# Two-layer transformer block with attention, convolution and gated feed-forward on 544 tokens

A Trainium2 kernel in Tile, and a series of changes to it. Each change is traced through the code, then its result is given.

Each layer runs input projections, a convolution branch, attention, a mix stage and a gated feed-forward stage over two halves of 272 tokens. Every `dense` product splits its operands into a rounded high part and a low part and sums three matmuls in one PSUM bank; most gate and up columns use seven products of combined half-blocks instead of eight. Most weights arrive on the SP queue in two `raw` slots, are split by ACT and DVE into three `wp` slots or into 17 shared slots of tag `b`, and `feed`, `loaded`, `tick()` and `claim` decide when. SP, Pool and PE run in code order, and ACT and DVE do so inside `manual_schedule`. Tile adds the waits between engines and gives each tile a slot at its first write.

## The inputs

The reference program's inputs, by name, type and shape:

~~~text
x_prompt: float32 [1, 512, 1024]
x_sample: float32 [1, 32, 1024]
state_conv: float32 [2, 1, 2, 1024]
cache_ckv: float32 [2, 1, 512, 256]
cache_krope: float32 [2, 1, 512, 32]
w_in: float32 [2, 1024, 5792]
norm_attn_pre: float32 [2, 1024]
norm_attn_post: float32 [2, 1024]
norm_q: float32 [2, 384]
norm_kv: float32 [2, 256]
w_uq: float32 [2, 384, 1536]
w_ukv: float32 [2, 256, 2048]
conv_w: float32 [2, 3, 1024]
w_conv_out: float32 [2, 1024, 1024]
w_attn_out: float32 [2, 1024, 1024]
w_merge: float32 [2, 1024, 1024]
norm_ffn_pre: float32 [2, 1024]
norm_ffn_post: float32 [2, 1024]
w_gate_up: float32 [2, 1024, 5632]
w_down: float32 [2, 2816, 1024]
~~~

## The kernel

This version passes the check below. Parts that the changes do not touch are left out, as marked.

~~~python
from contextlib import ExitStack
import concourse.bass as bass
import concourse.tile as tile
from concourse import mybir
from concourse._compat import with_exitstack
F32 = mybir.dt.float32
F32R = mybir.dt.float32r
I32 = mybir.dt.int32
AF = mybir.ActivationFunctionType
ALU = mybir.AluOpType
AX = mybir.AxisListType
P = 128
NL = 2
T = 544
TH = 272
NP = 512
NS = 32
PB = NP - TH
NC = 8
FFC = 22
EPS = 1e-6
QSCALE2 = 96.0
GO = {"attn_pre": 0, "attn_post": 8, "ffn_pre": 16, "ffn_post": 24, "q": 32, "kv": 35, "conv": 37}
NG = 61
VEC = {mybir.EngineType.DVE, mybir.EngineType.Activation}
TB3 = (0, 128, 144)
SHUF = [(i + 16) % 32 for i in range(32)]
# ... lines 28 to 52 left out
):
    nc = tc.nc
    pe, dve, act, pool = nc.tensor, nc.vector, nc.scalar, nc.gpsimd
    const = ctx.enter_context(tc.tile_pool(name="const", bufs=1))
    rawp = ctx.enter_context(tc.tile_pool(name="rawp", bufs=1))
    wp = ctx.enter_context(tc.tile_pool(name="wp", bufs=1))
    bp = ctx.enter_context(tc.tile_pool(name="bp", bufs=17))
    tp = ctx.enter_context(tc.tile_pool(name="tp", bufs=6))
    sp = ctx.enter_context(tc.tile_pool(name="sp", bufs=6))
    psp = ctx.enter_context(tc.tile_pool(name="psp", bufs=1, space=bass.MemoryType.PSUM))
    dramp = ctx.enter_context(tc.tile_pool(name="dramp", bufs=1, space=bass.MemoryType.DRAM))
    uid = [0]
    def nm(s):
        uid[0] += 1
        return f"{s}_{uid[0]}"
    def blk(shape, dt=F32, s="b"):
        return bp.tile(shape, dt, tag="b", name=nm(s))
    def tmp(shape, dt=F32, s="t"):
        return tp.tile(shape, dt, tag="t", name=nm(s))
    def small(shape, dt=F32, s="s"):
        return sp.tile(shape, dt, tag="s", name=nm(s))
    def tiny(shape, s="y"):
        return sp.tile(shape, F32, tag="y", name=nm(s), bufs=16)
    wide = [False]
    turn = [0]
    cnt = {}
    def ring(key, n):
        cnt[key] = cnt.get(key, -1) + 1
        return f"{key}{cnt[key] % n}"
    def bank(tag):
        t = ring(tag, {"d": 3, "s": 2, "t": 2, "v": 1}[tag])
        return psp.tile([P, 512], F32, tag=t, name=nm("ps_" + t))
    def psd(n=512):
        tag = "d"
        if wide[0]:
            tag = "dstdstd"[turn[0] % 7]
            turn[0] += 1
        return bank(tag)[:, :n]
    def f32(ap):
        return ap.bitcast(F32)
    ident = const.tile([P, P], F32, name="ident")
    ones = const.tile([P, P], F32, name="ones")
    cosT = const.tile([P, T], F32, name="cosT")
    sinT = const.tile([P, T], F32, name="sinT")
    gn = const.tile([P, NL, NG], F32, name="gn")
    histt = const.tile([P, NL, NC, 2], F32, name="histt")
# ... lines 99 to 101 left out
    x_mid = [dramp.tile([2, P, NC, TH], F32, name=f"x_mid{l}") for l in range(NL)]
    x_end = dramp.tile([2, P, NC, TH], F32, name="x_end")
    def g(l, key, c):
        return gn[:, l, GO[key] + c : GO[key] + c + 1]
    def split(hi, lo, src, eng_hi=None):
        act.copy(hi, src)
        dve.tensor_sub(lo, src, f32(hi))
    def raw_tile(spare=False):
        return blk([P, 1024], F32, "raw") if spare else rawp.tile([P, 1024], F32, tag=ring("raw", 2), name=nm("raw"))
    def w_tile(big):
        return blk([P, 2, 1024], F32R, "w") if big else wp.tile([P, 2, 1024], F32R, tag=ring("w", 3), name=nm("w"))
    def prep(src, width, big=False, spare=False):
        raw, w = raw_tile(spare), w_tile(big)
        nc.sync.dma_start(raw[:, :width], src)
        split(w[:, 0, :width], w[:, 1, :width], raw[:, :width])
        return w
    pre = {}
    def fetch(key, *args):
        if key not in pre:
            pre[key] = prep(*args)
    def take(key, *args):
        return pre.pop(key) if key in pre else prep(*args)
    feed, loaded, free, now = [], [], [0], [0]
    def load_next():
        key, src, width, gate = feed.pop(0)
        raw = raw_tile()
        nc.sync.dma_start(raw[:, :width], src)
        loaded.append((key, raw, width, gate, now[0]))
    def split_next():
        key, raw, width, gate, _ = loaded.pop(0)
        w = w_tile(gate is not None)
        split(w[:, 0, :width], w[:, 1, :width], raw[:, :width])
        pre[key] = w
        if gate is None:
            free[0] -= 1
    def tick():
        now[0] += 1
        if loaded and loaded[0][4] <= now[0] - 2 and (loaded[0][3]() if loaded[0][3] is not None else free[0] > 0):
            split_next()
        if feed and len(loaded) < 2:
            load_next()
    def claim(key):
        while key not in pre:
            if not loaded:
                load_next()
            split_next()
        return pre.pop(key)
    def mm3(ps, whi, wlo, xhi, xlo, first, last):
        pe.matmul(ps, lhsT=wlo, rhs=xhi, start=first, stop=False)
        pe.matmul(ps, lhsT=whi, rhs=xlo, start=False, stop=False)
        pe.matmul(ps, lhsT=whi, rhs=xhi, start=False, stop=last)
    def dense(ps, w, rhs, nk, off=0, k0=0, first=True, last=True):
        for k in range(nk):
            o = off + k * P
            mm3(ps, w[:, 0, o : o + P], w[:, 1, o : o + P], rhs[0][:, k0 + k, :], rhs[1][:, k0 + k, :],
                first and k == 0, last and k == nk - 1)
            if chains and (k % 4 == 3 or k == nk - 1):
                step()
    chains = []
    def step():
        with tc.high_priority(offset=100):
            for ch in list(chains):
                if next(ch, 0) == 0:
                    chains.remove(ch)
    def drain():
        while chains:
            step()
    class Acc:
        def __init__(self):
            self.t = None
            self.q = []
        def square(self, src):
            sq = small([P, TH], s="sq")
            act.activation(sq, src, AF.Square)
            self.q.append(sq)
        def merge(self):
            sq = self.q.pop(0)
            if self.t is None:
                self.t = sq
            else:
                n = small([P, TH], s="acc")
                dve.tensor_add(n, self.t, sq)
                self.t = n
        def add(self, src):
            self.square(src)
            self.merge()
    def rsqrt_cols(accs):
        n = 3 * len(accs)
        ps = psd(n)
        v = tiny([P, 12], "v")[:, :n]
# ... lines 192 to 206 left out
        dve.scalar_tensor_tensor(y, t, 0.5625, y, op0=ALU.add, op1=ALU.mult)
        return [y[:, 3 * i : 3 * i + 3] for i in range(len(accs))]
    def bcast(y, tag="v"):
        ps = bank(tag)[:, :TH]
        for b, o in enumerate(TB3):
            pe.transpose(ps[:, o : o + P], y[:, b : b + 1].to_broadcast([P, P]), ident)
        return ps
    FS = 1.0 / (NC * P)
    def stages(n, *fs):
        for t in range(n + len(fs) - 1):
            for d, f in enumerate(fs):
                if 0 <= t - d < n:
                    f(t - d)
    NW = NC // 2
    def pair(t, c):
        return t[:, 2 * c : 2 * c + 2, :]
    def wide_r(r):
        return r.unsqueeze(1).to_broadcast([P, 2, TH])
    class Acc2:
        def __init__(self):
            self.q = []
            self.w = None
            self.t = None
        def square(self, src):
            sq = tmp([P, 2, TH], s="sqw")
            act.activation(sq, src, AF.Square)
            self.q.append(sq)
        def merge(self):
            sq = self.q.pop(0)
            if self.w is None:
                self.w = sq
            else:
                dve.tensor_add(self.w, self.w, sq)
        def fold(self):
            self.t = small([P, TH], s="acc")
            dve.tensor_add(self.t, self.w[:, 0, :], self.w[:, 1, :])
    def norm_split(l, key, src, r):
        hi = blk([P, NC, TH], F32R, "hh")
        lo = blk([P, NC, TH], F32R, "hl")
        t = {}
        def scale(c):
            t[c] = tmp([P, 2, TH], s="hf")
            dve.tensor_mul(t[c], pair(src, c), wide_r(r))
            for e in range(2):
                act.mul(hi[:, 2 * c + e, :], t[c][:, e, :], g(l, key, 2 * c + e))
        def low(c):
            for e in range(2):
                cc = 2 * c + e
                dve.scalar_tensor_tensor(lo[:, cc, :], t[c][:, e, :], g(l, key, cc), f32(hi[:, cc, :]),
                                         op0=ALU.mult, op1=ALU.subtract)
        stages(NW, scale, low)
        return hi, lo
    def post_chain(pre_l, pre_key, m, acc, xb, x_dst, gaps, hf, full=None, raw=None, scales=None, keep=None):
        def pause(i):
            for _ in range(gaps[i]):
                yield
# ... lines 263 to 266 left out
        acc2 = Acc2()
        if raw is not None:
            hi = blk([P, NC, TH], F32R, "gh")
            lo = blk([P, NC, TH], F32R, "gl")
        def scale(c):
            dve.tensor_mul(pair(m, c), pair(m, c), wide_r(r))
        def resid(c):
            dve.tensor_add(pair(xb, c), pair(m, c), pair(xb, c))
            (nc.scalar if pre_key is None else nc.gpsimd).dma_start(pair(x_dst, c), pair(xb, c))
            if pre_key is None:
                return
            if raw is not None:
                for k in (2 * c, 2 * c + 1):
                    act.mul(hi[:, k, :], xb[:, k, :], g(pre_l, pre_key, k))
            else:
                acc2.square(pair(xb, c))
        def low(c):
            for k in (2 * c, 2 * c + 1):
                dve.scalar_tensor_tensor(lo[:, k, :], xb[:, k, :], g(pre_l, pre_key, k), f32(hi[:, k, :]),
                                         op0=ALU.mult, op1=ALU.subtract)
            acc2.square(pair(xb, c))
        if pre_key is None:
            stages(NW, scale, resid)
            return
        fs = (scale, resid) + (() if raw is None else (low,)) + (lambda c: acc2.merge(),)
        for t in range(NW + len(fs) - 1):
            for i, f in enumerate(fs):
                if 0 <= t - i < NW:
                    f(t - i)
            yield from pause(4)
        acc2.fold()
        if raw is not None:
            raw[hf] = hi, lo
        yield from pause(2)
        d = rsqrt_cols([(acc2, FS, EPS)])[0]
        yield from pause(3)
        r = bcast(d)
        if raw is not None:
            if keep is not None:
                keep[hf] = xb
            t, r = r, scales[0][:, hf, :]
            act.copy(r, t)
            scales[1].add(hf)
            yield from pause(5)
        if full is not None:
            full[hf] = norm_split(pre_l, pre_key, xb, r)
    class P1Src:
        def __init__(self, a, b):
            self.s = a, b
        def __contains__(self, hf):
            return hf in self.s[hf]
        def __getitem__(self, hf):
            return self.s[hf][hf]
    def first_chain(hf, raw, rr, full):
        xb = blk([P, NC, TH], F32, "x0")
        hi = blk([P, NC, TH], F32R, "gh")
        lo = blk([P, NC, TH], F32R, "gl")
        raw[hf] = hi, lo
        acc = Acc2()
        def load(q):
            nc.sync.dma_start(pair(xb, q), pair(x0[hf], q))
        def scale(q):
            for c in (2 * q, 2 * q + 1):
                act.mul(hi[:, c, :], xb[:, c, :], g(0, "attn_pre", c))
                dve.scalar_tensor_tensor(lo[:, c, :], xb[:, c, :], g(0, "attn_pre", c), f32(hi[:, c, :]),
                                         op0=ALU.mult, op1=ALU.subtract)
# ... lines 333 to 346 left out
    def rope_apply(xr):
        sh = tmp([P, T], s="sh")
        dve.stream_shuffle(sh, xr, SHUF)
        dve.tensor_mul(sh, sh, sinT)
        dve.tensor_mul(xr, xr, cosT)
        dve.tensor_add(xr, xr, sh)
# ... lines 353 to 356 left out
    with tc.manual_schedule(engines=VEC):
        raw, w = raw_tile(True), w_tile(False)
        for q in range(NW):
            s = slice(256 * q, 256 * q + 256)
            load_a(q)
            nc.sync.dma_start(raw[:, s], w_in[0, 0, :, s])
            scale_a(q)
            split(w[:, 0, s], w[:, 1, s], raw[:, s])
        pre[("in", 0, 0)] = w
        fetch(("in", 0, 1), w_in[0, 1], 1024, False, True)
        next(norm_a)
        fetch(("in", 0, 2), w_in[0, 2], 1024)
# ... lines 369 to 372 left out
    H = (0, 2, 3, 4, 6, 9, 10, 12, 14)
    F = (3, 3, 0, 2, 0)
    GM = ((1, 3, 8, 9, 0, 0), (7, 2, 10, 6, 0, 0))
    GD = ((1, 3, 5, 3, 0, 0), (2, 3, 7, 4, 1, 4))
    for l in range(NL):
        wide[0] = True
        def win_tiles(ms, run=1, src=None):
            src = h if src is None else src
            ms = list(ms)
            for a in range(0, len(ms), run):
                ws = {}
                for hf in range(2):
                    for m in ms[a : a + run]:
                        if m not in ws:
                            ws[m] = claim(("in", l, m)) if run > 1 and l > 0 else take(("in", l, m), w_in[l, m], 1024)
                        while hf not in src:
# ... lines 389 to 392 left out
        def gate_u(ue, cs, hf, ps):
            if hf == 0:
                dve.tensor_mul(ue[:, 2 : 2 + TH], cs[0], ps)
            else:
                dve.tensor_mul(ue[:, 2 + TH : 2 + NP], cs[1][:, :PB], ps[:, :PB])
                dve.tensor_mul(ue[:, NP + 4 :], cs[1][:, PB:], ps[:, PB:])
# ... lines 399 to 424 left out
        def qk_norms(hf):
            qk[hf], qk[2 + hf] = rsqrt_cols([(acck[hf], 1.0 / 256, EPS), (accq[hf], QSCALE2 / 384, EPS * QSCALE2)])
        if l == 0:
            pend = []
            def evict(n):
                for _ in range(n):
                    p1_evict(*pend.pop(0))
# ... lines 432 to 447 left out
            def w3(m):
                if m == 5:
                    nc.sync.dma_start(cosT, rope[0])
                    nc.sync.dma_start(sinT, rope[1])
                fetch(("in", 0, m), w_in[0, m], 1024, True, m in (4, 5))
# ... lines 453 to 483 left out
        qsn = const.tile([P, 8, 64], F32, tag="qsn", name=nm("qsn"))
        pool.memset(qsn, 0.0)
        z = [blk([P, NC, TH], F32, "z") for _ in range(2)]
        ncv = const.tile([P, NC, 4], F32, name=f"ncv{l}")
        def conv_units():
            for i in range(NC):
# ... lines 490 to 504 left out
                L = NP + NS + 2
# ... lines 506 to 519 left out
        def gate_units():
            for hf in range(2):
                tg[hf] = blk([P, NC, TH], F32, "tg")
            for m in range(NC):
                wg = prep(w_in[l, 30 + m], 1024)
                for hf in range(2):
                    ps = psd(TH)
                    dense(ps, wg, h[hf], NC)
                    act.copy(tg[hf][:, m, :], ps)
                    yield
        def chain_units():
            yield from conv_units()
            yield from gate_units()
        du = chain_units()
        def fill(n=1):
            for _ in range(n):
                next(du, None)
# ... lines 537 to 562 left out
        cns = const.tile([NS, 2, 256], F32R, tag="cns", name=nm("cns"))
# ... lines 564 to 574 left out
        TB = {(0, 1): (0, 0), (0, 0): (0, 256), (1, 0): (1, 0), (1, 1): (1, 256), (1, 2): (2, 256), (1, 3): (2, 0)}
        vs = {}
        def attn_group(r):
            wa = prep(w_a[l, r, :, 0:384], 384)
            xr = tmp([P, T], s="xr")
            for hf in range(2):
                ps = psd(TH)
                dense(ps, wa, qn[hf], 3)
                act.copy(xr[:, hf * TH : (hf + 1) * TH], ps)
            rope_apply(xr)
            split(rh, rl, xr[:, :NP])
            for i in range(4):
                s = slice(32 * i, 32 * i + 32)
                split(qbd[s, 0, r, s], qbd[s, 1, r, s], xr[s, NP:])
# ... lines 589 to 618 left out
        def prep_q(j):
            for hf in range(2):
                ps = psd(TH)
                dense(ps, wbs[j], qn[hf], 3)
                n = TH if hf == 0 else PB
                for i in range(2):
                    s = slice(64 * i, 64 * i + 64)
                    split(slot[i][s, 0, hf * TH : hf * TH + n], slot[i][s, 1, hf * TH : hf * TH + n], ps[s, :n])
                    if hf == 1:
                        act.copy(qsn[s, j, 32 * i : 32 * i + 32], ps[s, PB:])
        probs = {}
        last_exp = [None]
        def attn_s(k, qt):
            sl = slot[k % 2]
            n = (256, 256, 384, 512)[qt]
            nk = (qt + 1) * P
            ps = bank("s")
            q = slice(qt * P, qt * P + P)
            mm3(ps[:, :n], sl[:, 0, q], sl[:, 1, q], sl[:, 2, :n], sl[:, 3, :n], True, True)
            mx = tiny([P, 1])
            dve.tensor_reduce(mx, ps[:, :nk], axis=AX.X, op=ALU.max, negate=True)
# ... lines 640 to 646 left out
        TP = (((1, 1, 1), (2, 0, 0), (3, 1, 0)),
              ((0, 2, 0), (1, 3, 0), (2, 2, 1), (3, 3, 1)),
              ((1, 3, 3), (2, 2, 2), (3, 3, 2)))
        def attn_t(b):
            pt = bank("t")
            for o, qt, kt in TP[b]:
                pe.transpose(pt[:, o * P : o * P + P], probs[qt][:, kt * P : kt * P + P], ident)
            o = 0 if b == 1 else P
            split(pth[:, b, o:], ptl[:, b, o:], pt[:, o:])
        def attn_pv(k):
# ... lines 657 to 660 left out
            for qp in range(2):
                nkt = 2 + 2 * qp
                for kt in range(nkt):
                    b, o = TB[(qp, kt)]
                    both = v[:, kt, a : a + 2, :]
                    out = pv[:, qp * 256 : qp * 256 + 256]
                    pe.matmul(out, lhsT=both, rhs=ptl[:, b, o : o + 256], start=kt == 0, stop=False)
                    pe.matmul(out, lhsT=both, rhs=pth[:, b, o : o + 256], start=False, stop=kt == nkt - 1)
            s, low = slice(64 * i, 64 * i + 64), slice(64 - 64 * i, P - 64 * i)
            rest = tmp([P, NP], s="rest")
# ... lines 671 to 680 left out
        for k in range(16):
# ... lines 682 to 690 left out
            attn_t(0)
            if k % 4 == 0 and k > 0:
                attn_v(k // 4)
            if k % 2 == 1 and k < 15:
                prep_k(k // 2 + 1)
            if k % 4 == 2 and k < 14:
                attn_group(k // 4 + 1)
            fill()
            attn_t(1)
            attn_t(2)
            if k % 2 == 1 and k < 15:
                prep_q(k // 2 + 1)
            if k in H:
# ... lines 704 to 708 left out
        for src, dst in ((ckv_t, ct[:, :, :, :NP]), (ckv_n, cn)):
            raw = rawp.tile([P, 1024], F32, tag=ring("raw", 2), name=nm("raw"))
            nc.sync.dma_start(raw, src[l])
            rr = raw.rearrange("p (a b) -> p a b", a=2 if src is ckv_t else 4)
            split(dst[:, 0], dst[:, 1], rr)
        act.copy(ct[:, :, :, NP:], f32(c[:, :, :, NP:]))
        qcs, prs, ptss = {}, {}, {}
        def smp_q(hh):
            uk = rawp.tile([P, 4, 256], F32, tag=ring("raw", 2), name=nm("uk"))
            nc.sync.dma_start(uk, w_ukt[l, hh])
            qc = blk([P, 2, 2, 256], F32R, "qc")
            for m in range(2):
                ps = psd(256)
                for j in range(4):
                    pe.matmul(ps[:, j * 64 : j * 64 + 64], lhsT=uk[:, j, m * P : m * P + P],
                              rhs=qsn[:, 4 * hh + j, :], start=True, stop=True)
                split(qc[:, 0, m, :], qc[:, 1, m, :], ps)
            qcs[hh] = qc
        def smp_s(hh, gi):
# ... lines 728 to 731 left out
            for n0 in (0, TH):
                ps = bank("s")[:, :TH]
                ns = slice(n0, n0 + TH)
                for k in range(2):
                    mm3(ps, qc[:, 0, k, gg], qc[:, 1, k, gg], ct[:, 0, k, ns], ct[:, 1, k, ns], k == 0, False)
                mm3(ps, qbd[:, 0, 2 * hh + gi], qbd[:, 1, 2 * hh + gi], krs[:, 0, ns], krs[:, 1, ns], False, True)
                mx = tiny([P, 1])
                dve.tensor_reduce(mx, ps, axis=AX.X, op=ALU.max, negate=True)
# ... lines 740 to 768 left out
        def smp_c(hh):
            pts, pte = ptss[hh]
            cx = tmp([P, 2, 256], s="cx")
            for m in range(2):
                ps = psd(256)
                mo = slice(m * P, m * P + P)
                for kt in range(4):
                    mm3(ps, cn[:, 0, kt, mo], cn[:, 1, kt, mo], pts[:, 0, kt, :], pts[:, 1, kt, :], kt == 0, False)
                mm3(ps, cns[:, 0, mo], cns[:, 1, mo], pte[:, 0, :], pte[:, 1, :], False, True)
                act.copy(cx[:, m, :], ps)
            cxs[hh] = cx
        def smp_v(hh):
            uv = rawp.tile([P, 2, 512], F32, tag=ring("raw", 2), name=nm("uv"))
            nc.sync.dma_start(uv, w_uv[l, hh])
            ps = psd(256)
            for j in range(4):
                for m in range(2):
                    pe.matmul(ps[:, j * 64 : j * 64 + 64], lhsT=uv[:, m, j * P : j * P + P],
                              rhs=cxs[hh][:, m, j * 64 : j * 64 + 64], start=m == 0, stop=m == 1)
            p4 = ps.rearrange("p (j i q) -> p j i q", j=4, i=2)
            for i in range(2):
                s = slice(64 * i, 64 * i + 64)
                act.copy(at[1][s, 4 * hh : 4 * hh + 4, PB:], p4[s, :, i, :])
        def expand(src, dst):
            for hf in range(2):
                hi = blk([P, NC, TH], F32R, "xh")
                lo = blk([P, NC, TH], F32R, "xl")
                for q in range(4):
                    s = slice(2 * q, 2 * q + 2)
                    split(hi[:, s, :], lo[:, s, :], src[hf][:, s, :])
                dst.append((hi, lo))
# ... lines 800 to 831 left out
        for m in range(NC):
            wo = prep(w_mix[l, m], 1024)
            for hf in range(2):
                ps = psd(TH)
                dense(ps, wo, zz[hf], NC)
                dve.tensor_mul(tg[hf][:, m, :], tg[hf][:, m, :], ps)
        mxb = [(blk([P, NC, TH], F32R, "mh"), blk([P, NC, TH], F32R, "ml")) for _ in range(2)]
        for m in range(NC):
            wg = prep(w_in[l, 38 + m], 1024)
            sg = [None, None]
            for hf in range(2):
                ps = psd(TH)
                dense(ps, wg, h[hf], NC)
                sg[hf] = small([P, TH], s="sg")
                act.activation(sg[hf], ps, AF.Sigmoid)
            wo = prep(w_mix[l, 8 + m], 1024)
            for hf in range(2):
                ps = psd(TH)
                dense(ps, wo, aa[hf], NC)
                dve.tensor_mul(sg[hf], sg[hf], ps)
                dve.tensor_add(sg[hf], sg[hf], tg[hf][:, m, :])
                split(mxb[hf][0][:, m, :], mxb[hf][1][:, m, :], sg[hf])
        def tail(units, key, widths, rhs, l, post_key, pre_l, pre_key, x_src, x_dst, gaps, outs, before=None):
            mres = [blk([P, NC, TH], F32, "m") for _ in range(2)]
            accs = [Acc(), Acc()]
            ws = {}
            left = [NC, NC]
            for n, (m, hf) in enumerate(units):
                left[hf] -= 1
                ps = psd(TH)
                if before is not None:
                    before(m, hf)
                for pi, wdt in enumerate(widths):
                    if (m, pi) not in ws:
                        ws[(m, pi)] = claim((key, m, pi))
                    dense(ps, ws[(m, pi)], rhs(hf, pi), wdt // P, first=pi == 0, last=pi == len(widths) - 1)
                    if (m, 1 - hf) not in units[n + 1 :] or (m, hf) == (5, 0) and len(widths) > 1:
                        del ws[(m, pi)]
                        if key == "mg" and m < 3 or key == "dn" and m != 6:
                            free[0] += 1
                    if pi < len(widths) - 1:
                        tick()
                done.add((key, m, hf))
                if accs[hf].q:
                    accs[hf].merge()
                accs[hf].square(ps)
                act.mul(mres[hf][:, m, :], ps, g(l, post_key, m))
                if left[hf] == 0:
                    accs[hf].merge()
                if (key, m, hf) == ("mg", 0, 1):
                    act.activation(tiny([P, 1]), ones[:, 0:1], AF.Silu)
                tick()
                if left[hf] == 0:
                    xb = blk([P, NC, TH], F32, "xb")
                    for q in range(NW):
                        nc.gpsimd.dma_start(pair(xb, q), pair(x_src(hf), q))
                    chains.append(post_chain(pre_l, pre_key, mres[hf], accs[hf], xb, x_dst(hf), gaps[hf], hf, **outs[hf]))
        done = set()
        last = l == NL - 1
        GR, GN = 4, 6
        DW = (1024, 1024, 768)
        def after(*u):
            return lambda: u in done
        def w_g(j, gate):
            return ("gu", j), w_gu[l, j], 1024, gate
        def w_d(m, gate):
            return [(("dn", m, p), w_dn[l, m, :, 1024 * p : 1024 * p + DW[p]], DW[p], gate) for p in range(3)]
        feed += [(("mg", m, 0), w_mix[l, 16 + m], 1024, None if m < 3 else lambda: True) for m in range(8)]
        feed += [w_g(j, None) for j in range(3)] + [w_g(j, after("mg", j, 1)) for j in range(3, 2 * GR)]
        feed += [w_g(j, None) for j in range(2 * GR, 2 * GN)]
        xs = x0 if l == 0 else x_end
        r2 = tmp([P, 2, TH], s="r2")
        vec = tc.manual_schedule(engines=VEC)
        vec.__enter__()
        free[0] = 3
        load_next()
        for _ in range(3):
            load_next()
            split_next()
        load_next()
        now[0] += 1
        units = [(m, hf) for hf in range(2) for m in range(8)]
        h2, ready, keep = {}, set(), {}
        tail(units, "mg", (1024,), lambda hf, pi: mxb[hf], l, "attn_post", l, "ffn_pre",
                  lambda hf: xs[hf], lambda hf: x_mid[l][hf], GM,
                  [dict(raw=h2, scales=(r2, ready), keep=keep)] * 2)
        fx = [blk([P, 4, 2, TH], F32, "fx") for _ in range((FFC + 3) // 4)]
        wg, held, sls = {}, [], {}
        def gate(i, hf, ps):
            sl = small([P, TH], s="sl")
            dve.tensor_mul(sl, ps, r2[:, hf, :])
            act.activation(sl, sl, AF.Silu)
            sls[(i, hf)] = sl
        def up(i, hf, ps):
            sl = sls[(i, hf)]
            dve.tensor_mul(sl, sl, r2[:, hf, :])
            dve.tensor_mul(fx[i // 4][:, i % 4, hf, :], sl, ps)
        xf = {}
        later = []
        def form(name, k, src):
            if name not in xf:
                xf[name] = blk([P, 2, 4, TH], F32R, "xf")
            hi, lo = xf[name][:, 0, k : k + 2, :], xf[name][:, 1, k : k + 2, :]
            act.copy(hi, src)
            while later:
                later.pop(0)()
            later.append(lambda: dve.tensor_sub(lo, src, f32(hi)))
        def x_forms():
            def quarter(hf, half, k):
                return keep[hf][:, 4 * half + k : 4 * half + k + 2, :]
            for hf in range(2):
                while hf not in ready:
                    yield False
                for half in range(2):
                    for k in (0, 2):
                        q = quarter(hf, half, k)
                        for e in range(2):
                            c = 4 * half + k + e
                            dve.scalar_tensor_tensor(q[:, e, :], q[:, e, :], g(l, "ffn_pre", c), r2[:, hf, :],
                                                     op0=ALU.mult, op1=ALU.mult)
                        if hf == 0 or half == 1:
                            form(("B11", "B21", "", "B22")[2 * hf + half], k, q)
                        yield True
            b11, b21, b12, b22 = [lambda k, hf=hf, half=half: quarter(hf, half, k) for hf in range(2) for half in range(2)]
            for name, o, x, y, op in (("T1", b11, b11, b12, ALU.subtract), ("T3", b12, b22, b12, ALU.subtract),
                                      ("T2", b22, b22, b11, ALU.add), ("T4", b21, b22, b21, ALU.subtract)):
                for k in (0, 2):
                    dve.tensor_tensor(o(k), x(k), y(k), op=op)
                    form(name, k, o(k))
                    yield True
            while later:
                later.pop(0)()
        NB = FFC - GN
        wt, rws = {}, {}
        wlater = []
        def w_load(b):
            def src(u, half):
                return w_gu[l, 2 * (GN + b) + u, :, 512 * half : 512 * half + 512]
            ra = blk([P, 2048], F32, "ra")
            g0, s3, s2, s1 = [ra[:, o : o + 512] for o in range(0, 2048, 512)]
            nc.sync.dma_start(s1, src(1, 0))
            nc.sync.dma_start(s3, src(1, 0))
            nc.sync.dma_start(s2, src(0, 0))
            nc.sync.dma_start(g0, src(0, 0))
            nc.gpsimd.dma_start(s1, src(1, 1), accum_op=ALU.add)
            nc.gpsimd.dma_start(s3, src(0, 0), accum_op=ALU.add)
            nc.gpsimd.dma_start(s2, s1, accum_op=ALU.add)
            rb = rawp.tile([P, 1024], F32, tag=ring("raw", 2), name=nm("raw"))
            nc.sync.dma_start(rb[:, 0:512], src(0, 1))
            u1 = tmp([P, 512], s="u1")
            nc.sync.dma_start(u1, src(1, 1))
            rws[b] = ra, rb, u1
        def produce(n):
            b, j = n // 4, n % 4
            if b >= NB:
                return
            ra, rb, u1 = rws[b]
            if j == 2:
                dve.tensor_add(rb[:, 512:1024], ra[:, 1024:1536], rb[:, 0:512])
            src = (ra[:, 0:1024], ra[:, 1024:2048], rb, u1)[j]
            wd = 512 if j == 3 else 1024
            w = wt[n] = w_tile(n % 5 < 2 or b == NB - 1)
            act.copy(w[:, 0, :wd], src)
            while wlater:
                wlater.pop(0)()
            wlater.append(lambda: dve.tensor_sub(w[:, 1, :wd], src, f32(w[:, 0, :wd])))
            if n == 4 * NB - 1:
                wlater.pop(0)()
            if j == 2 and b + 2 < NB:
                w_load(b + 2)
        runs = [(i, hf) for hf in range(2) for i in range(GR)] + [(i, hf) for i in range(GR, GN) for hf in range(2)]
        xg = x_forms()
        xdone, xq = [False], [0]
        for n, (i, hf) in enumerate(runs):
            while hf not in h2:
                step()
            pss = []
            for u in range(2):
                if (i, u) not in wg:
                    wg[(i, u)] = claim(("gu", 2 * i + u))
                ps = psd(TH)
                normed = i >= GR and hf == 0
                if normed:
                    for half in range(2):
                        q = xf[("B11", "B21")[half]]
                        dense(ps, wg[(i, u)], (q[:, 0], q[:, 1]), 4, off=512 * half, first=half == 0, last=half == 1)
                else:
                    dense(ps, wg[(i, u)], h2[hf], NC)
                if hf == 1 and not 3 <= 2 * i + u < 2 * GR:
                    free[0] += 1
                pss.append(ps)
                if normed:
                    if u == 0:
                        sls[(i, hf)] = sl = small([P, TH], s="sl")
                        act.activation(sl, ps, AF.Silu)
                    else:
                        dve.tensor_mul(fx[i // 4][:, i % 4, hf, :], sls[(i, hf)], ps)
                elif hf in ready:
                    while held:
                        a = held.pop(0)
                        gate(a[0], a[1], a[2][0])
                        up(a[0], a[1], a[2][1])
                    if u == 0:
                        gate(i, hf, ps)
                    else:
                        if (i, hf) not in sls:
                            gate(i, hf, pss[0])
                        up(i, hf, ps)
                tick()
                d = 2 * n + u - 4 * GR
                if n >= GR - 1:
                    for _ in range(2 if d < 0 else 1):
                        if next(xg, None) is None:
                            break
                if d == 1:
                    w_load(0)
                if d == 5:
                    w_load(1)
                if d in (4, 6):
                    produce(xq[0])
                    xq[0] += 1
            if (i, hf) not in sls:
                held.append((i, hf, pss))
        for _ in xg:
            pass
        while chains:
            step()
        for m in (0, 1, 2, 3, 4, 5, 6, 7, 5):
            feed += w_d(m, None if m != 6 else after("dn", 3, 0))
        if not last:
            feed += [(("in", l + 1, m), w_in[l + 1, m], 1024, after("dn", 7, 0) if m < 8 else None) for m in range(10)]
        ff = [[(blk([P, n, TH], F32R, "fh"), blk([P, n, TH], F32R, "fl")) for n in (8, 8, 6)] for _ in range(2)]
        def f_split(hf, gi, k):
            s = slice(k, k + 2)
            split(ff[hf][gi][0][:, s, :], ff[hf][gi][1][:, s, :], fx[2 * gi + k // 4][:, k % 4 : k % 4 + 2, hf, :])
        todo = [(hf, gi, k) for hf in range(2) for gi, n in enumerate((8, 8, 6)) for k in range(0, n, 2)]
        order = ("B11", "T3", "T2", "T1", "B21", "B22", "T4")
        for b in range(NB):
            i = GN + b
            sl, up2 = tmp([P, 2, TH], s="slp"), tmp([P, 2, TH], s="upp")
            banks = {}
            for f in range(7):
                n = 4 * b + f // 2
                ps = banks[f] = psd(TH)
                w, o = wt[n], 512 * (f % 2)
                x = xf[order[f]]
                for k in range(4):
                    s = slice(o + k * P, o + k * P + P)
                    mm3(ps, w[:, 0, s], w[:, 1, s], x[:, 0, k, :], x[:, 1, k, :], k == 0, k == 3)
                if f == 0:
                    act.copy(sl[:, 0, :], ps)
                elif f == 2:
                    dve.tensor_sub(sl[:, 1, :], sl[:, 0, :], ps)
                    dve.tensor_add(up2[:, 0, :], sl[:, 1, :], banks[1])
                elif f == 3:
                    dve.tensor_add(up2[:, 1, :], up2[:, 0, :], ps)
                    dve.tensor_add(sl[:, 1, :], sl[:, 1, :], ps)
                elif f == 4:
                    dve.tensor_add(sl[:, 0, :], sl[:, 0, :], ps)
                elif f == 5:
                    dve.tensor_add(sl[:, 1, :], sl[:, 1, :], ps)
                    act.activation(sl, sl, AF.Silu)
                elif f == 6:
                    dve.tensor_add(up2[:, 0, :], up2[:, 0, :], ps)
                    dve.scalar_tensor_tensor(fx[i // 4][:, i % 4, :, :], up2, -1.0, sl, op0=ALU.mult, op1=ALU.mult)
                while b == 0 and f < 2 and xq[0] < 3 + f:
                    produce(xq[0])
                    xq[0] += 1
                if f in (1, 3, 5, 6):
                    produce(n + 4)
                e = f if b == NB - 1 else -1
                if b == NB - 2 and f in (4, 6) or e == 2:
                    load_next()
                if e in (0, 5):
                    split_next()
                if e in (1, 2, 3, 4):
                    f_split(*todo.pop(0))
        free[0] = 0
        def f_splits(m, hf):
            if (m, hf) == (0, 0):
                for _ in range(4):
                    f_split(*todo.pop(0))
                split_next()
                for _ in range(9):
                    f_split(*todo.pop(0))
            while todo and (m, hf) == (0, 1):
                f_split(*todo.pop(0))
        units = [(m, hf) for m in range(5) for hf in range(2)] + [(5, 0), (6, 0), (7, 0), (7, 1), (6, 1), (5, 1)]
        h, raws, sready = {}, {}, set()
        outs = [{}, {}]
        if not last:
            rr = tmp([P, 2, TH], s="rr")
            outs = [dict(full=h), dict(full=h, raw=raws, scales=(rr, sready))]
        tail(units, "dn", DW, lambda hf, pi: ff[hf][pi], l, "ffn_post", l + 1, None if last else "attn_pre",
             lambda hf: x_mid[l][hf], lambda hf: y_out[hf] if last else x_end[hf], GD, outs, f_splits)
        if last:
            drain()
            vec.__exit__(None, None, None)
def _layout(inputs):
    import numpy as np
    d = {k: np.asarray(v) for k, v in inputs.items()}
    def tiles(w, mt):
        k, n = w.shape
        return np.ascontiguousarray(w.reshape(k // P, P, n // mt, mt).transpose(2, 1, 0, 3)).reshape(n // mt, P, -1)
    def halves(x):
        return np.ascontiguousarray(x.reshape(2, TH, NC, P).transpose(0, 3, 2, 1))
    a = {}
    a["x0"] = halves(np.concatenate([d["x_prompt"][0], d["x_sample"][0]], axis=0))
    a["hist"] = np.ascontiguousarray(d["state_conv"][:, 0].reshape(NL, 2, NC, P).transpose(3, 0, 2, 1))
    gl = []
# ... lines 1142 to 1149 left out
    a["rope"] = np.stack([np.tile(np.concatenate([cos, cos]), (4, 1)), np.tile(np.concatenate([-sin, sin]), (4, 1))]).astype(np.float32)
# ... lines 1151 to 1160 left out
    a["krope_t"] = np.ascontiguousarray(np.tile(d["cache_krope"][:, 0].transpose(0, 2, 1), (1, 4, 1)))
    win, wa, wb, wmix, wgu, wdn, wukt, wuv = ([] for _ in range(8))
    for l in range(NL):
        w = d["w_in"][l]
        cols = [w[:, 3072:3712], np.tile(w[:, 3712:3744], (1, 4))]
# ... lines 1166 to 1186 left out
_OUTS = [("y_out", (2, P, NC, TH)), ("conv_out", (NL, P, NC, 4)), ("ckv_out", (NL, P, 2, T)), ("kr_out", (NL, 32, T))]
def kernel(**inputs):
    import numpy as np
    import concourse.bacc as bacc
    from concourse.bass_utils import run_bass_kernel_spmd
    nc = bacc.Bacc("TRN2", target_bir_lowering=False, num_devices=1)
    a = _layout(inputs)
    arrays, args = {}, []
    for name, v in a.items():
        arrays[f"in_{name}"] = v
        args.append(nc.dram_tensor(f"in_{name}", v.shape, F32, kind="ExternalInput").ap())
    for name, shape in _OUTS:
        args.append(nc.dram_tensor(f"out_{name}", shape, F32, kind="ExternalOutput").ap())
# ... lines 1200 to 1206 left out
    def o(v):
        return np.ascontiguousarray(v)
# ... lines 1209 to 1211 left out
~~~

## The check

Each version is built for the chip and then run in the instruction-level simulator with its race detector on. The run must end, and the outputs must be finite and agree with the reference within bounds. A version can fail by a data race (a PSUM bank conflict among them), a semaphore race, a deadlock, NaN or inf, wrong values, a read of memory that it has not written, or a refusal by the build. The simulator fills memory that was never written with NaN and refuses most reads of bytes that still belong to an earlier tile. Tile gives a tile its slot at its first write; tiles of one tag take their slots in the order in which the code first writes them, while other ready work may be reordered; a deadlock over slots is found when the kernel is built.

## Change 1, to the kernel above

~~~diff
--- before.py
+++ after.py
@@ -122,9 +122,19 @@
     def take(key, *args):
         return pre.pop(key) if key in pre else prep(*args)
     feed, loaded, free, now = [], [], [0], [0]
+    def direct():
+        return bool(feed) and feed[0][0][0] == "in" and feed[0][3] is not None
+    halves = []
     def load_next():
+        wide_raw = direct()
         key, src, width, gate = feed.pop(0)
-        raw = raw_tile()
+        if wide_raw:
+            if not halves:
+                t = blk([P, 2, 1024], F32, "raw2")
+                halves.extend((t[:, 0, :], t[:, 1, :]))
+            raw = halves.pop(0)
+        else:
+            raw = raw_tile()
         nc.sync.dma_start(raw[:, :width], src)
         loaded.append((key, raw, width, gate, now[0]))
     def split_next():
@@ -138,7 +148,11 @@
         now[0] += 1
         if loaded and loaded[0][4] <= now[0] - 2 and (loaded[0][3]() if loaded[0][3] is not None else free[0] > 0):
             split_next()
-        if feed and len(loaded) < 2:
+        if direct():
+            for _ in range(2):
+                if direct() and feed[0][3]():
+                    load_next()
+        elif feed and len(loaded) < 2:
             load_next()
     def claim(key):
         while key not in pre:
@@ -864,7 +878,12 @@
                 for pi, wdt in enumerate(widths):
                     if (m, pi) not in ws:
                         ws[(m, pi)] = claim((key, m, pi))
-                    dense(ps, ws[(m, pi)], rhs(hf, pi), wdt // P, first=pi == 0, last=pi == len(widths) - 1)
+                    half = wdt // P // 2 if key == "dn" and hf == 1 and m > 4 else 0
+                    if half:
+                        dense(ps, ws[(m, pi)], rhs(hf, pi), half, first=pi == 0, last=False)
+                        tick()
+                    dense(ps, ws[(m, pi)], rhs(hf, pi), wdt // P - half, off=half * P, k0=half,
+                          first=pi == 0 and not half, last=pi == len(widths) - 1)
                     if (m, 1 - hf) not in units[n + 1 :] or (m, hf) == (5, 0) and len(widths) > 1:
                         del ws[(m, pi)]
                         if key == "mg" and m < 3 or key == "dn" and m != 6:
~~~

The change loads gated next-layer `in` weights into halves of a `raw2` tile from `bp`, issues up to two per `tick()` once their gate holds, and runs each weight piece of the late `dn` units of half 1 as two `dense` calls. Two things are to be checked: whether `raw2` and the `w` tiles obtain tag `b` slots without a cyclic wait, and whether the split `dense` calls cover each k once in one accumulation group.

`direct()` turns true once the 27 `dn` entries of `feed` are loaded. The last of them is loaded after the first tile of the second `m` 5 is split, and that needs `free[0]`, which the `m` 7 tiles keep below 1 until unit (7, 1). `ff[0]` is read last in (7, 0). Tag `b` then holds six `ff[1]`, two `m`, one `xb` and three `dn` 6 tiles, 12 in all; the eight gated keys add four `raw2`, 16. `hh` and `hl` of half 0 come after its `m` is read: at most 17 of 17. Big `w` tiles start in (5, 1), after the `dn` 6 tiles are read, and each pair of splits returns one `raw2`. No first write waits for later work.

For `hf == 1` and `m > 4` a 1024 piece runs k 0 to 3, then 4 to 7 with `off=half * P` and `k0=half`; 768 runs 3 and 3. `start` is set only at `pi` 0, k 0, and `stop` only at `pi` 2, k 5. `tick()` issues no matmul, so the bank holds one group.

Verdict: it passes the check.

Result: the version passed the check.

## Change 2, to the kernel above

~~~diff
--- before.py
+++ after.py
@@ -1045,11 +1045,11 @@
                             break
                 if d == 1:
                     w_load(0)
-                if d == 5:
-                    w_load(1)
-                if d in (4, 6):
+                if d in (3, 5, 6, 7):
                     produce(xq[0])
                     xq[0] += 1
+                if d == 7:
+                    w_load(1)
             if (i, hf) not in sls:
                 held.append((i, hf, pss))
         for _ in xg:
~~~

The change runs `produce` at `d` 3, 5, 6 and 7 instead of 4 and 6, and moves `w_load(1)` from `d == 5` to `d == 7`. Two things are to be checked: whether `w_load(2)`, called by `produce(2)` ahead of `w_load(1)`, leaves every `ra` and `rb` tile a slot in time, and whether the `wp` slots taken by `produce` are released by work ordered earlier.

`ring("raw", 2)` alternates two slots. `produce(2)` at `d` 6 calls `w_load(2)` ahead of `w_load(1)`, so the `rb` tiles come in the order 0, 2, 1, 3, and `rb` 3 needs the slot of `rb` 2. `w_load(3)` is called by `produce(6)` in pass b 0, f 5. `rb` 2 is read by `produce(10)` at b 1, f 5, and by the subtraction that `produce(11)` flushes at f 6.

Behind the `rb` 3 load on SP stands `nc.sync.dma_start(u1, src(1, 1))`, the first write of a tag `t` tile. `sl` of b 1 is a later tile of tag `t`, so `act.copy(sl[:, 0, :], ps)` at f 0 cannot be placed before it. ACT and DVE keep code order, so `produce(10)` and `produce(11)` stand behind `sl`. `rb` 3 waits for `rb` 2, `rb` 2 for `sl`, `sl` for `u1`, and `u1` for `rb` 3.

The `wp` slots are in order: `produce(2)` takes that of gate/up tile 9, read at `d` 3, and `produce(3)` that of tile 10, read at `d` 6. The circle over `raw` remains.

Verdict: it deadlocks.

Result: the version deadlocked.

~~~text
DeadlockException: Deadlock detected!
Tile raw_1184_8272 (needed by I-8273, InstDMACopy from kernel.py::980) is waiting for a slot of tag 'raw1' of pool 'rawp' (bufs=1); all of that tag's slots are held by raw_1153_8108.
If the tiles on a line above must be live at the same time, raise bufs= for their tag or give some of them another tag.
  line 1200, in kernel: with tile.TileContext(nc, schedule_with_timeline_sim=True) as tc, tc.manual_schedule(engines={mybir.EngineType.SP, mybir.EngineType.Pool, mybir.EngineType.PE}):
~~~

## Change 3, to the kernel above

~~~diff
--- before.py
+++ after.py
@@ -1100,11 +1100,11 @@
                 if f in (1, 3, 5, 6):
                     produce(n + 4)
                 e = f if b == NB - 1 else -1
-                if b == NB - 2 and f in (4, 6) or e == 2:
+                if b == NB - 2 and f in (4, 6) or e in (1, 4, 6):
                     load_next()
-                if e in (0, 5):
+                if e in (0, 3, 5):
                     split_next()
-                if e in (1, 2, 3, 4):
+                if e in (1, 2, 4, 5):
                     f_split(*todo.pop(0))
         free[0] = 0
         def f_splits(m, hf):
~~~

In the last pass over `b`, the change calls `load_next` at `e` 1, 4 and 6, `split_next` at 0, 3 and 5, and `f_split` at 1, 2, 4 and 5. Two things are to be checked: whether each `raw` ring tile is released before its next load must proceed, and whether the `split_next` in `f_splits` finds a `wp` slot whose release needs no later `f_split`.

Pass b 14 loads `("dn", 0, 0)` and `("dn", 0, 1)`. In the last pass `e` 0 splits the first, so `e` 1 can load tile (0, 2) into its `raw` slot. `e` 3 splits (0, 1), `e` 4 loads (1, 0), `e` 5 splits (0, 2), `e` 6 loads (1, 1). Up to here each `raw` slot is read before its next load.

The three `wp` slots now hold all of `m` 0, and `loaded` starts with (1, 0). In `f_splits` at (0, 0) `split_next` pops (1, 0) and needs the `wp` slot of (0, 0), which units (0, 0) and (0, 1) both read. Eight `f_split` calls precede it, 4 in the pass and 4 here; they fill `ff[0][0]` and `ff[0][1]`. `ff[0][2]` is written by calls behind it.

ACT stops at the copy into that `w`. PE stops in unit (0, 0) at `pi` 2, waiting for `ff[0][2]`. The matmuls of (0, 1) that would release the slot stand behind on PE. The circle closes, and the `raw` slot of (1, 0) stays held too, so the load of (1, 2) issued by `tick()` cannot proceed.

Verdict: it deadlocks.

Result: the version deadlocked.

~~~text
DeadlockException: Deadlock detected!
Tile raw_1428_10250 (needed by I-10251, InstDMACopy from kernel.py::128) is waiting for a slot of tag 'raw1' of pool 'rawp' (bufs=1); all of that tag's slots are held by raw_1418_10152.
Tile w_1427_10205 (needed by I-10206, InstTensorCopy from kernel.py::107) is waiting for a slot of tag 'w2' of pool 'wp' (bufs=1); all of that tag's slots are held by w_1411_10083.
If the tiles on a line above must be live at the same time, raise bufs= for their tag or give some of them another tag.
  line 1200, in kernel: with tile.TileContext(nc, schedule_with_timeline_sim=True) as tc, tc.manual_schedule(engines={mybir.EngineType.SP, mybir.EngineType.Pool, mybir.EngineType.PE}):
~~~

## Change 4, to the kernel above

~~~diff
--- before.py
+++ after.py
@@ -1010,23 +1010,11 @@
                 if (i, u) not in wg:
                     wg[(i, u)] = claim(("gu", 2 * i + u))
                 ps = psd(TH)
-                normed = i >= GR and hf == 0
-                if normed:
-                    for half in range(2):
-                        q = xf[("B11", "B21")[half]]
-                        dense(ps, wg[(i, u)], (q[:, 0], q[:, 1]), 4, off=512 * half, first=half == 0, last=half == 1)
-                else:
-                    dense(ps, wg[(i, u)], h2[hf], NC)
+                dense(ps, wg[(i, u)], h2[hf], NC)
                 if hf == 1 and not 3 <= 2 * i + u < 2 * GR:
                     free[0] += 1
                 pss.append(ps)
-                if normed:
-                    if u == 0:
-                        sls[(i, hf)] = sl = small([P, TH], s="sl")
-                        act.activation(sl, ps, AF.Silu)
-                    else:
-                        dve.tensor_mul(fx[i // 4][:, i % 4, hf, :], sls[(i, hf)], ps)
-                elif hf in ready:
+                if hf in ready:
                     while held:
                         a = held.pop(0)
                         gate(a[0], a[1], a[2][0])
@@ -1047,7 +1035,7 @@
                     w_load(0)
                 if d == 5:
                     w_load(1)
-                if d in (4, 6):
+                if d in (3, 5, 6, 7):
                     produce(xq[0])
                     xq[0] += 1
             if (i, hf) not in sls:
@@ -1094,27 +1082,18 @@
                 elif f == 6:
                     dve.tensor_add(up2[:, 0, :], up2[:, 0, :], ps)
                     dve.scalar_tensor_tensor(fx[i // 4][:, i % 4, :, :], up2, -1.0, sl, op0=ALU.mult, op1=ALU.mult)
-                while b == 0 and f < 2 and xq[0] < 3 + f:
-                    produce(xq[0])
-                    xq[0] += 1
                 if f in (1, 3, 5, 6):
                     produce(n + 4)
                 e = f if b == NB - 1 else -1
-                if b == NB - 2 and f in (4, 6) or e == 2:
+                if b == NB - 2 and f in (4, 6) or e in (1, 4, 6):
                     load_next()
-                if e in (0, 5):
+                if e in (0, 3, 5):
                     split_next()
-                if e in (1, 2, 3, 4):
+                if e in (1, 2, 4, 5):
                     f_split(*todo.pop(0))
         free[0] = 0
         def f_splits(m, hf):
-            if (m, hf) == (0, 0):
-                for _ in range(4):
-                    f_split(*todo.pop(0))
-                split_next()
-                for _ in range(9):
-                    f_split(*todo.pop(0))
-            while todo and (m, hf) == (0, 1):
+            while todo and todo[0][0] == hf:
                 f_split(*todo.pop(0))
         units = [(m, hf) for m in range(5) for hf in range(2)] + [(5, 0), (6, 0), (7, 0), (7, 1), (6, 1), (5, 1)]
         h, raws, sready = {}, {}, set()
~~~

The change sends all gate and up products of the `runs` loop through `h2`, moves the early `produce` calls, reschedules last-pass loads and splits, and makes `f_splits` drain `todo` per half without `split_next`. Two things are to be checked: whether tag `b` has slots for `xf`, `ra` and `w` tiles while `h2[0]` lives longer, and whether `split_next` needs only `wp` slots released by earlier-ordered work.

From n 8 on, the big gate/up tiles 3 to 7 and the `m` tiles have had their last readers. Tag `b` holds at most four `h2`, two `keep`, two `fx` and seven `xf`: 15. `ra` at `d` 1 makes 16, the big `w` of `produce(0)` at `d` 3 makes 17. The `dense` at `d` 5 reads `h2[0]` last and returns two slots before `w_load(1)` and `produce(1)` take two. `ra` of `w_load(2)` at `d` 6 is an eighteenth only if all seven `xf` are written while `keep` lives; the rest of `x_forms` then needs no new slot and frees `keep`. An `xf` first written after that `ra` follows the `dense` at `d` 7, which reads `h2[1]` last.

`produce(2)` and `produce(3)` use the `wp` slots of gate/up tiles 9 and 10, read at `d` 3 and `d` 6. In the last pass `e` 0, 3 and 5 split the three `m` 0 tiles into the slots of `wt` 57, 58 and 59, all read in pass b 14. `free[0] = 0` then holds (1, 0) and (1, 1) in `loaded` until (0, 1) deletes its weights. `f_splits` runs 7 calls at (0, 0) and 11 at (0, 1), none behind a blocked split. `h2` is not normalised, and `gate` and `up` now multiply these columns by `r2` as they do the others.

Verdict: it passes the check.

Result: the version passed the check.

## Change 5, on top of change 1

~~~diff
--- before.py
+++ after.py
@@ -150,7 +150,7 @@
             split_next()
         if direct():
             for _ in range(2):
-                if direct() and feed[0][3]():
+                if direct() and feed[0][3]() and len(loaded) < 4:
                     load_next()
         elif feed and len(loaded) < 2:
             load_next()
~~~

The change makes the direct branch of `tick()` call `load_next` only while `loaded` holds fewer than four entries. Two things are to be checked: whether the `raw2` tiles and big `w` tiles live under this limit fit the tag `b` slots beside `ff`, `m` and `xb`, and whether `claim` still reaches every `in` key in feed order with splits that do not wait on later work.

When `direct()` turns true in unit (7, 1), `loaded` holds two tiles of the second `m` 5, so two `in` keys enter; a third enters after the next split. The last `dn` tile stays at the head until (5, 1), so at most three keys, in two `raw2`, are loaded before that. Tag `b` holds six `ff[1]`, two `m`, one `xb`, three `dn` 6 tiles and two `raw2`: 14, and at most 15 with `hh` and `hl`, which follow the last read of half 0's `m`. The first big `w` is written after `pi` 0 of (5, 1), when the `dn` 6 tiles and two `ff[1]` have been read. Four consecutive keys touch three `raw2` at most, so the count stays below 17.

`feed` and `loaded` are both popped at index 0, so keys come in order 0 to 9. The ticks of (5, 1) load keys 3 to 7, one after each split. `claim` calls `load_next` without the limit when `loaded` is empty, so no key is stranded. Keys 8 and 9 go to `wp`, whose slots the second `m` 5 gives back in (5, 1), ahead of those splits.

Verdict: it passes the check.

Result: the version passed the check.

## Change 6, to the kernel above

~~~diff
--- before.py
+++ after.py
@@ -1108,13 +1108,7 @@
                     f_split(*todo.pop(0))
         free[0] = 0
         def f_splits(m, hf):
-            if (m, hf) == (0, 0):
-                for _ in range(4):
-                    f_split(*todo.pop(0))
-                split_next()
-                for _ in range(9):
-                    f_split(*todo.pop(0))
-            while todo and (m, hf) == (0, 1):
+            while todo and todo[0][0] == hf:
                 f_split(*todo.pop(0))
         units = [(m, hf) for m in range(5) for hf in range(2)] + [(5, 0), (6, 0), (7, 0), (7, 1), (6, 1), (5, 1)]
         h, raws, sready = {}, {}, set()
~~~

The change replaces the body of `f_splits` with one loop that runs `f_split` while the head of `todo` belongs to the current `hf`, dropping its `split_next` call. Two things are to be checked: whether `claim` splits the remaining loaded `dn` tile into a `wp` slot that can be free by then, and whether all `ff[hf]` parts are written before `dense` reads them.

At the end of the last pass `pre` holds `("dn", 0, 0)` and `("dn", 0, 1)`, split at `e` 0 and 5, and `loaded` holds (0, 2). `free[0]` is 0, so no `tick()` in unit (0, 0) splits it; `claim` does at `pi` 2. Its `wp` slot is the third in the ring, last used by `wt` 59, since tiles 60 to 63 come from `bp`. Tile 59 is read at b 14, f 6, ahead of this split on PE. The first `tick()` loads (1, 0) into the `raw` slot of (0, 1), which was read at `e` 5.

`todo` has 22 entries, 11 for each half. `e` 1 to 4 run 4 of them, and `before` at (0, 0) runs the 7 left with head 0; at (0, 1) it runs the 11 of half 1. `before(m, hf)` stands ahead of every `dense` of its unit, so all of `ff[hf]` is written ahead of its readers. At the first write of `ff[1]` tag `b` holds six `fx`, six `ff[0]` and one `m`; two more make 15 of 17, and half 1 then releases `fx`.

Verdict: it passes the check.

Result: the version passed the check.

## Change 7, to the kernel above

~~~diff
--- before.py
+++ after.py
@@ -122,9 +122,19 @@
     def take(key, *args):
         return pre.pop(key) if key in pre else prep(*args)
     feed, loaded, free, now = [], [], [0], [0]
+    def direct():
+        return bool(feed) and feed[0][0][0] == "in" and feed[0][3] is not None
+    halves = []
     def load_next():
+        wide_raw = direct()
         key, src, width, gate = feed.pop(0)
-        raw = raw_tile()
+        if wide_raw:
+            if not halves:
+                t = blk([P, 2, 1024], F32, "raw2")
+                halves.extend((t[:, 0, :], t[:, 1, :]))
+            raw = halves.pop(0)
+        else:
+            raw = raw_tile()
         nc.sync.dma_start(raw[:, :width], src)
         loaded.append((key, raw, width, gate, now[0]))
     def split_next():
~~~

The change makes `load_next` place gated next-layer `in` weights in halves of a `raw2` tile from `bp`, leaving `tick()` as it was. Two things are to be checked: whether `raw2`, first written when `tick()` loads without consulting the gate, gets a tag `b` slot without blocking tiles its release depends on, and whether each half stays valid until `split_next` has read it.

`tick()` loads the first `in` key when one entry is left in `loaded` and the 27 `dn` entries are out of `feed`. By then the second tile of the repeated `m` 5 is split, for which `free[0]` must rise; the three `m` 7 tiles hold the `wp` slots until unit (7, 1). So `raw2` is first written after (7, 0), the unit its gate names. Tag `b` holds at most six `ff[1]`, two `m`, one `xb`, three `dn` 6 tiles and the `hh` and `hl` of half 0: 14, and `raw2` is the fifteenth. In (5, 1) the `dn` 6 tiles are gone, and a second `raw2` with two big `w` makes 15 again. Neither SP nor ACT waits for a slot that later work must free.

The two entries of `halves` are disjoint runs of 1024 columns of one tile. Each is written by its own DMA and read by the copy and the subtraction of its `split`, and the tile is released after all of these. Eight gated keys use four tiles in pairs, so no half is handed out twice, and `loaded` keeps the half with its key.

Verdict: it passes the check.

Result: the version passed the check.

## Change 8, on top of change 4

~~~diff
--- before.py
+++ after.py
@@ -1028,7 +1028,7 @@
                 tick()
                 d = 2 * n + u - 4 * GR
                 if n >= GR - 1:
-                    for _ in range(2 if d < 0 else 1):
+                    for _ in range(2):
                         if next(xg, None) is None:
                             break
                 if d == 1:
~~~

The change advances `xg` up to two steps per `tick()` for every `d`, where it took one step once `d` reached 0. Two things are to be checked: whether the earlier first writes of `xf` tiles find tag `b` slots whose releases do not depend on later ordered work, and whether the in-place updates of `keep` stay ordered after the copies and `later` subtractions that read them.

`x_forms` first writes seven `xf` tiles whatever the number of steps per `tick()`. From n 8 on, the big gate/up tiles and the `m` tiles have had their last readers, and tag `b` holds at most four `h2`, two `keep`, two `fx` and seven `xf`: 15. `ra` at `d` 1 makes 16 and the big `w` at `d` 3 makes 17. The `dense` at `d` 5 reads `h2[0]` last, and two slots return before `w_load(1)` and `produce(1)` take two. At `d` 6 `ra` of `w_load(2)` lacks a slot only if all `xf` are written and `keep` still lives; the remaining steps release `keep` without a new `b` tile. An `xf` first written after that `ra` follows the `dense` at `d` 7, the last reader of `h2[1]`.

Two `next` calls keep the generator's own order. `form` flushes the previous subtraction, so those of B11 and B21 are issued by the first `form` of "B22", and the last of B22 by the first of "T1". T1 writes `b11` after that of B11; T3 writes `b12` after T1 read it; T2 writes `b22` after T3 and after B22's subtractions; T4 writes `b21` last. DVE keeps this order, and Tile makes the writes of `b11`, `b22` and `b21` wait for the ACT copy.

Verdict: it passes the check.

Result: the version passed the check.

## Change 9, on top of change 8

~~~diff
--- before.py
+++ after.py
@@ -1038,6 +1038,8 @@
                 if d in (3, 5, 6, 7):
                     produce(xq[0])
                     xq[0] += 1
+                if d == 7:
+                    w_load(1)
             if (i, hf) not in sls:
                 held.append((i, hf, pss))
         for _ in xg:
~~~

The change adds a call of `w_load(1)` at `d == 7` after the `produce` step, with the call at `d == 5` kept. Two things are to be checked: whether the tiles of both `w_load(1)` calls and of `w_load(2)` get `b`, `raw` and `t` slots without a cyclic wait, and whether `produce` reads through `rws[1]` only tiles whose loads and accumulations are complete.

The `raw` slots alternate: `w_load(0)` takes the first, `w_load(1)` at `d` 5 the second, `w_load(2)` from `produce(2)` at `d` 6 the first, and the repeated `w_load(1)` at `d` 7 the second. The earlier `rb` there has no reader, so its slot comes free after its own DMA. The next call, `w_load(3)` from `produce(6)` at b 0, f 5, therefore lands on the slot of `w_load(2)`. That `rb` is read by `produce(10)` at b 1, f 5, and by the subtraction flushed in `produce(11)` at f 6.

On SP the `u1` load of `w_load(3)` stands behind its `rb` load. `u1` is a tag `t` tile, and `sl` of b 1 is a later one, so `act.copy(sl[:, 0, :], ps)` at f 0 waits for `u1` to be placed. `produce(10)` and `produce(11)` follow `sl` on ACT and DVE. `rb` waits for `produce(11)`, that for `sl`, `sl` for `u1`, `u1` for `rb`: a circle.

`rws[1]` names the second set, and `produce(4)` to `produce(7)` wait for its loads and accumulations, so the data there are complete.

Verdict: it deadlocks.

Result: the version deadlocked.

~~~text
DeadlockException: Deadlock detected!
Tile raw_1187_8288 (needed by I-8289, InstDMACopy from kernel.py::980) is waiting for a slot of tag 'raw0' of pool 'rawp' (bufs=1); all of that tag's slots are held by raw_1156_8124.
If the tiles on a line above must be live at the same time, raise bufs= for their tag or give some of them another tag.
  line 1181, in kernel: with tile.TileContext(nc, schedule_with_timeline_sim=True) as tc, tc.manual_schedule(engines={mybir.EngineType.SP, mybir.EngineType.Pool, mybir.EngineType.PE}):
~~~
